# A change to a kernel

A Trainium2 kernel in Tile. Each change is traced through the code before it is run; then its result is given, and at the end why.

## The inputs

From the reference program:

~~~python
D_MODEL = 2048
BATCH = 1
SEQ = 512
DEPTH = 1
D_MIX = D_MODEL
NSA_WIDTH = D_MIX // 2
NSA_HEAD_DIM = 64
NSA_HEADS = NSA_WIDTH // NSA_HEAD_DIM
NSA_KV_HEADS = 4
NSA_GROUP = NSA_HEADS // NSA_KV_HEADS
NSA_KV_WIDTH = NSA_KV_HEADS * NSA_HEAD_DIM
CMP_BLOCK = 32
CMP_STRIDE = 16
CMP_HIDDEN = 4 * NSA_HEAD_DIM
SEL_BLOCK = 64
SEL_TOP = 8
SEL_BONUS = 1.0e4
WINDOW = 512
Q_BLOCK = 128
HGRN_WIDTH = D_MIX - NSA_WIDTH
HGRN_HEAD_DIM = 128
HGRN_HEADS = HGRN_WIDTH // HGRN_HEAD_DIM
HGRN_CHUNK = 64
EPS = 1e-6
NEG_INF = -1e30
IN_SPLITS = [NSA_WIDTH] + [NSA_KV_WIDTH] * 6 + [3 * NSA_HEADS, NSA_WIDTH] + [HGRN_WIDTH] * 4
D_IN = sum(IN_SPLITS)
kernel_name = "hymba_nsa_hgrn2_layer"
_drawn_inputs = setup_inputs
def setup_inputs(seed: int = 0) -> dict:
    key = jax.random.key(seed)
    ks = jax.random.split(key, 16)
    nrm = lambda k, shape, s: jax.random.normal(k, shape, dtype=jnp.float32) * s
    gain = lambda k, shape: 1.0 + nrm(k, shape, 0.02)
    return {
        "x": nrm(ks[0], (BATCH, SEQ, D_MODEL), 1.0),
        "norm_in": gain(ks[1], (DEPTH, D_MODEL)),
        "w_in": nrm(ks[2], (DEPTH, D_MODEL, D_IN), D_MODEL ** -0.5),
        "cmp_pe_k": nrm(ks[3], (DEPTH, CMP_BLOCK, NSA_HEAD_DIM), 0.1),
        "cmp_w1_k": nrm(ks[4], (DEPTH, CMP_BLOCK * NSA_HEAD_DIM, CMP_HIDDEN), (CMP_BLOCK * NSA_HEAD_DIM) ** -0.5),
        "cmp_w2_k": nrm(ks[5], (DEPTH, CMP_HIDDEN, NSA_HEAD_DIM), CMP_HIDDEN ** -0.5),
        "cmp_pe_v": nrm(ks[6], (DEPTH, CMP_BLOCK, NSA_HEAD_DIM), 0.1),
        "cmp_w1_v": nrm(ks[7], (DEPTH, CMP_BLOCK * NSA_HEAD_DIM, CMP_HIDDEN), (CMP_BLOCK * NSA_HEAD_DIM) ** -0.5),
        "cmp_w2_v": nrm(ks[8], (DEPTH, CMP_HIDDEN, NSA_HEAD_DIM), CMP_HIDDEN ** -0.5),
        "lower_bounds": nrm(ks[9], (DEPTH + 1, HGRN_WIDTH), 0.1),
        "nsa_out_norm": gain(ks[10], (DEPTH, NSA_WIDTH)),
        "hgrn_out_norm": gain(ks[11], (DEPTH, HGRN_WIDTH)),
        "w_out": nrm(ks[12], (DEPTH, D_MIX, D_MODEL), D_MIX ** -0.5),
        "final_norm": gain(ks[13], (D_MODEL,)),
    }
def setup_inputs(seed=0):
    import zlib
    import numpy as np
    out = dict(_drawn_inputs(seed))
    spreads = {}
    factors = {'norm_in': 2.769,
     'cmp_pe_k': 8.0,
     'nsa_out_norm': 32.608,
     'hgrn_out_norm': 31.459,
     'final_norm': 7.692,
     'cmp_pe_v': 4.57}
    for name, (base, spread) in spreads.items():
        noise = np.random.default_rng([zlib.crc32(name.encode()), seed]).standard_normal(out[name].shape)
        drawn = base * np.exp(spread * noise) if base else spread * noise
        out[name] = __import__('jax').numpy.asarray(drawn.astype(out[name].dtype))
    for name, factor in factors.items():
        out[name] = (out[name] * factor).astype(out[name].dtype)
    return out
~~~

## The kernel

This version passes the check below. Parts that the changes do not touch are left out, as marked.

~~~python
from contextlib import ExitStack
import numpy as np
import concourse.bass as bass
import concourse.tile as tile
from concourse import mybir
from concourse._compat import with_exitstack
from concourse.masks import make_identity
FP32 = mybir.dt.float32
F32R = mybir.dt.float32r
I32 = mybir.dt.int32
AF = mybir.ActivationFunctionType
ALU = mybir.AluOpType
AX = mybir.AxisListType
P = 128
S = 512
D = 2048
NT = S // P
NK = D // P
HEADS = 16
GROUPS = 4
DH = 64
HH = 8
EPS = 1e-6
BIG = 1e30
WCOLS = 1024
WBUF = 3
NSLAB = 40
PJ = 4
AHEAD = 2
KWB = 4
EVA = "AD"
C_Q, C_KC, C_VC, C_KS, C_VS, C_KW, C_VW, C_GT, C_ZA = 0, 1024, 1280, 1536, 1792, 2048, 2304, 2560, 2608
C_QH, C_FH, C_IH, C_ZH = 3632, 4656, 5680, 6704
@with_exitstack
def hymba_layer(ctx: ExitStack, tc: tile.TileContext, x, norm_in, w_in, pe_k, w1_k, w2_k,
                pe_v, w1_v, w2_v, lower_bounds, nsa_norm, hgrn_norm, w_out, final_norm, out):
    nc = tc.nc
    x2 = x.rearrange("b t d -> (b t) d")
    out2 = out.rearrange("b t d -> (b t) d")
    w_in2 = w_in.rearrange("l d c -> (l d) c")
    w_out2 = w_out.rearrange("l d c -> (l d) c")
    const = ctx.enter_context(tc.tile_pool(name="const", bufs=1))
    big = ctx.enter_context(tc.tile_pool(name="big", bufs=1))
    slab = ctx.enter_context(tc.tile_pool(name="slab", bufs=NSLAB))
    small = ctx.enter_context(tc.tile_pool(name="small", bufs=2))
    psum = ctx.enter_context(tc.tile_pool(name="psum", bufs=1, space=bass.MemoryType.PSUM))
    cnt = [0, 0]
    def nm(s):
        cnt[0] += 1
        return f"{s}_{cnt[0]}"
    def sl(dt=FP32):
        return slab.tile([P, 512], dt, name=nm("s"), tag="s")
    def b8(tag, dt=FP32):
        return big.tile([P, 2048], dt, name=nm(tag), tag=tag, bufs=1)
    def b4(tag, bufs, dt=FP32):
        return big.tile([P, WCOLS], dt, name=nm(tag), tag=tag, bufs=bufs)
    def pj():
        return psum.tile([P, 512], FP32, name=nm("pj"), tag="pj", bufs=PJ)
    def ps_lp():
        return psum.tile([P, 512], FP32, name=nm("lp"), tag="lp", bufs=2)
    def ps_tp():
        return psum.tile([P, 512], FP32, name=nm("tp"), tag="tp", bufs=1)
    def ps_ot():
        return psum.tile([P, 512], FP32, name=nm("ot"), tag="ot", bufs=1)
    def sm(n, tag, dt=FP32, bufs=2):
        return small.tile([P, n], dt, name=nm(tag), tag=tag, bufs=bufs)
    def run(*gens):
        st = [[g, t, 0.0] for g, t in gens]
        while st:
            e = min(st, key=lambda e: e[2] / e[1])
            try:
                c = next(e[0])
                e[2] = max([o[2] / o[1] for o in st if o is not e]) * e[1] + 1e-6 if c is None else e[2] + c
            except StopIteration:
                st.remove(e)
    def chain(*gens):
        for g in gens:
            yield from g
    ident = const.tile([P, P], FP32, name="ident")
    make_identity(nc, ident)
    def rsqrt(ss, n, inv, tag, bufs=2):
        a = sm(n, tag + "a", bufs=bufs)
        nc.vector.tensor_scalar(a, ss, inv, EPS, ALU.mult, ALU.add)
        yi = sm(n, tag + "i", I32, bufs=bufs)
        nc.vector.tensor_scalar(yi, a.bitcast(I32), 1, None, ALU.logical_shift_right)
        nc.vector.tensor_scalar(yi, yi, -1, 0x5F3759DF, ALU.mult, ALU.add)
        y = yi.bitcast(FP32)
        t = sm(n, tag + "t", bufs=bufs)
        for _ in range(3):
            nc.vector.tensor_tensor(t, y, y, ALU.mult)
            nc.vector.tensor_tensor(t, t, a, ALU.mult)
            nc.vector.tensor_scalar(t, t, -0.5, 1.5, ALU.mult, ALU.add)
            nc.vector.tensor_tensor(y, y, t, ALU.mult)
        return y
    xt = [[sl() for _ in range(4)] for _ in range(NT)]
    gain_row = b8("hh0")[0:1, :]
    nc.scalar.dma_start(out=gain_row, in_=norm_in)
    for t in range(NT):
        for c in range(4):
            nc.sync.dma_start(out=xt[t][c], in_=x2[t * P:(t + 1) * P, c * 512:(c + 1) * 512])
    rows = const.tile([48, P], FP32, name="rows")
    nc.scalar.dma_start(out=rows[0:16, :], in_=lower_bounds.rearrange("l (h d) -> (l h) d", d=P))
    nc.scalar.dma_start(out=rows[16:32, :], in_=pe_k.rearrange("l (u i) d -> (l u) (i d)", i=2))
    nc.scalar.dma_start(out=rows[32:48, :], in_=pe_v.rearrange("l (u i) d -> (l u) (i d)", i=2))
    ones_row = const.tile([1, P], FP32, name="ones_row")
    nc.vector.memset(ones_row, 1.0)
    gain_ps = []
    for c in range(4):
        g = pj()
        nc.tensor.matmul(g, ones_row, gain_row[:, c * 512:(c + 1) * 512], start=True, stop=True)
        gain_ps.append(g)
    hT_hi = [b8(f"hh{q}", F32R).rearrange("p (k t) -> p k t", k=4) for q in range(4)]
    hT_lo = [b8(f"hl{q}", F32R).rearrange("p (k t) -> p k t", k=4) for q in range(4)]
    hT = [[q[k // 4][:, k % 4, :] for k in range(NK)] for q in (hT_hi, hT_lo)]
    def split(src_ps, hi, lo):
        nc.scalar.copy(hi, src_ps)
        nc.vector.tensor_tensor(lo, src_ps, hi.bitcast(FP32), ALU.subtract)
    for t in range(NT):
        ss4 = sm(4, "ss4")
        for c in range(4):
            junk = sl()
            nc.scalar.activation(junk, xt[t][c], AF.Square, accum_out=ss4[:, c:c + 1])
        ss = sm(1, "ss")
        nc.vector.tensor_reduce(ss, ss4, AX.X, ALU.add)
        rstd = rsqrt(ss, 1, 1.0 / D, "rx")
        for c in range(4):
            nc.vector.scalar_tensor_tensor(xt[t][c], xt[t][c], rstd, gain_ps[c], ALU.mult, ALU.mult)
            tps = ps_lp()
            for k in range(4):
                nc.tensor.transpose(tps[:, k * P:(k + 1) * P], xt[t][c][:, k * P:(k + 1) * P], ident)
            split(tps.rearrange("p (k t) -> p k t", k=4),
                  hT_hi[c][:, :, t * P:(t + 1) * P], hT_lo[c][:, :, t * P:(t + 1) * P])
    colp = ps_tp()
    nc.tensor.transpose(colp[:, 0:48], rows, ident[0:48, 0:48])
    col = const.tile([P, 48], FP32, name="col")
    nc.vector.tensor_copy(col, colp[:, 0:48])
    lbt = const.tile([P, 4, 8], FP32, name="lbt")
    l0, l1 = col[:, 0:8], col[:, 8:16]
    mx = lbt[:, 0]
    nc.vector.tensor_tensor(mx, l0, l1, ALU.max)
    nc.vector.tensor_tensor(lbt[:, 1], l0, mx, ALU.subtract)
    nc.vector.tensor_tensor(lbt[:, 2], l1, mx, ALU.subtract)
    nc.scalar.activation(lbt[:, 1:3], lbt[:, 1:3], AF.Exp)
    nc.vector.tensor_tensor(lbt[:, 2], lbt[:, 2], lbt[:, 1], ALU.add)
    nc.vector.reciprocal(lbt[:, 2], lbt[:, 2])
    nc.vector.tensor_tensor(lbt[:, 0], lbt[:, 1], lbt[:, 2], ALU.mult)
    lbB, lbA = lbt[:, 1], lbt[:, 3]
    nc.vector.tensor_scalar(lbB, lbt[:, 0], -0.5, 0.5, ALU.mult, ALU.add)
    nc.vector.tensor_scalar(lbA, lbt[:, 0], 0.5, 0.5, ALU.mult, ALU.add)
    dist = const.tile([P, 512], FP32, name="dist")
    nc.gpsimd.iota(dist, pattern=[[-1, 512]], base=384, channel_multiplier=1,
                   allow_small_or_imprecise_dtypes=True)
    mbias = const.tile([P, 512], FP32, name="mbias")
    nc.gpsimd.memset(mbias, 0.0)
    nc.gpsimd.affine_select(out=mbias, in_=mbias, pattern=[[-1, 512]], compare_op=ALU.is_ge,
                            fill=BIG, base=384, channel_multiplier=1)
    distc = const.tile([P, NT, 32], FP32, name="distc")
    nc.gpsimd.iota(distc, pattern=[[P, NT], [-16, 32]], base=-31, channel_multiplier=1,
                   allow_small_or_imprecise_dtypes=True)
    maskc = const.tile([P, NT, 32], FP32, name="maskc")
# ... lines 161 to 163 left out
    keepc = const.tile([P, NT, 32], FP32, name="keepc")
    nc.gpsimd.memset(keepc, 1.0)
    nc.gpsimd.affine_select(out=keepc, in_=keepc, pattern=[[P, NT], [-16, 32]], compare_op=ALU.is_ge,
                            fill=0.0, base=-31, channel_multiplier=1)
    hmf = [sl(), sl()]
    hmask = const.tile([P, 8, 128], I32, name="hmask")
    for m in hmf:
        nc.gpsimd.memset(m, 1.0)
    def window(v, h, step, lo, width):
        nc.gpsimd.affine_select(out=v, in_=v, pattern=[[0, 2], [-step, P // step], [0, h]], compare_op=ALU.is_ge,
                                fill=0.0, base=-lo, channel_multiplier=1)
        nc.gpsimd.affine_select(out=v, in_=v, pattern=[[0, 2], [step, P // step], [0, h]], compare_op=ALU.is_ge,
                                fill=0.0, base=lo + width - 1, channel_multiplier=-1)
    for mi, (h, step, lo, width) in enumerate([(1, 2, 0, 1), (2, 4, 0, 2), (4, 8, 2, 2), (4, 8, 0, 2),
                                               (8, 16, 0, 8), (16, 32, 8, 8), (16, 32, 0, 8)]):
        v = hmf[mi // 4][:, (mi % 4) * P:(mi % 4 + 1) * P]
        window(v.rearrange("p (j b h) -> p j b h", j=2, h=h), h, step, lo, width)
    for i in range(2):
        nc.vector.tensor_copy(hmask[:, 4 * i:4 * i + 4, :].rearrange("p a b -> p (a b)"), hmf[i])
    def load_w(src, k0, kt, c0, c, wt=None):
        raw = b4("raw", WBUF)[:, 0:kt * c].rearrange("p (k c) -> p k c", k=kt)
        nc.sync.dma_start(out=raw, in_=src[k0 * P:(k0 + kt) * P, c0:c0 + c].rearrange("(k p) c -> p k c", p=P))
        if wt is None:
            wt = (b4("whi", WBUF, F32R), b4("wlo", WBUF, F32R))
        hi, lo = [w[:, 0:kt * c].rearrange("p (k c) -> p k c", k=kt) for w in wt]
        nc.scalar.copy(hi, raw)
        nc.vector.tensor_tensor(lo, raw, hi.bitcast(FP32), ALU.subtract)
        return hi, lo
    def proj_fm(acc, c0, c):
        n = c // P
        kt = min(8, WCOLS // c)
        acc += [pj() for _ in range(n)]
        mm = 0.215 * 3
        for k0 in range(0, NK, kt):
            hi, lo = load_w(w_in2, k0, kt, c0, c)
            for j in range(n):
                for k in range(kt):
                    kk = k0 + k
                    hh, hl = hT[0][kk], hT[1][kk]
                    wh, wl = hi[:, k, j * P:(j + 1) * P], lo[:, k, j * P:(j + 1) * P]
                    nc.tensor.matmul(acc[j], wh, hh, start=kk == 0, stop=False)
                    nc.tensor.matmul(acc[j], wh, hl, start=False, stop=False)
                    nc.tensor.matmul(acc[j], wl, hh, start=False, stop=kk == NK - 1)
                    if k % 4 == 3 or k == kt - 1:
                        yield mm * (k % 4 + 1)
    def proj_tm(acc, src, aT, c0, c, done=None):
        kt = WCOLS // c
        while NK % kt:
            kt -= 1
        acc += [pj() for _ in range(NT)]
        mm = 0.215 * 3 * c / 512
        for k0 in range(0, NK, kt):
            hi, lo = load_w(src, k0, kt, c0, c)
            for t in range(NT):
                o = acc[t][:, 0:c]
                for k in range(kt):
                    kk = k0 + k
                    ah, al = aT[0][kk][:, t * P:(t + 1) * P], aT[1][kk][:, t * P:(t + 1) * P]
                    nc.tensor.matmul(o, ah, hi[:, k, :], start=kk == 0, stop=False)
                    nc.tensor.matmul(o, al, hi[:, k, :], start=False, stop=False)
                    nc.tensor.matmul(o, ah, lo[:, k, :], start=False, stop=kk == NK - 1)
                if done is not None and k0 + kt == NK:
                    done(t, acc[t])
                yield mm * kt
    def fm_time(c):
        return NK * 0.215 * 3 * c / P
    kc_hi = const.tile([P, P], F32R, name="kc_hi")
    kc_lo = const.tile([P, P], F32R, name="kc_lo")
    vc_bd = [sl() for _ in range(2)]
    for v in vc_bd:
        nc.gpsimd.memset(v, 0.0)
    def blocks(acc, pcol):
        kv = []
        for j in range(2):
            f = sl()
            nc.scalar.copy(f, acc[j])
            e, o = sl(), sl()
            nc.sync.dma_start(out=e[0:64, :], in_=f[0:64, :])
            nc.sync.dma_start(out=e[64:128, 0:511], in_=f[0:64, 1:512])
            nc.sync.dma_start(out=o[0:64, :], in_=f[64:128, :])
            nc.sync.dma_start(out=o[64:128, 0:511], in_=f[64:128, 1:512])
            kv += [e, o]
        blk = [sl() for _ in range(4)]
        for uq in range(4):
            b4_ = blk[uq].rearrange("p (u g n) -> p u g n", u=4, g=4)
            nc.gpsimd.memset(b4_[:, :, :, 31:32], 0.0)
            pe = col[:, pcol + uq * 4:pcol + uq * 4 + 4].unsqueeze(2).broadcast_to([P, 4, 31])
            for g in range(4):
                src = kv[g].rearrange("p (n u two) -> p u n two", u=8, two=2)
                n0 = uq // 2
                sv = src[:, (uq % 2) * 4:(uq % 2) * 4 + 4, n0:n0 + 31, 0]
                nc.vector.tensor_tensor(b4_[:, :, g, 0:31], sv, pe, ALU.add)
        return blk
    def compress(blk, w1, w2, is_k):
        w1h = []
        for u0 in range(0, 16, 4):
            w = b4("raw", WBUF).rearrange("p (u c) -> p u c", u=4)
            nc.sync.dma_start(out=w, in_=w1[0, u0 * P:(u0 + 4) * P, :].rearrange("(u p) c -> p u c", p=P))
            w1h.append(w)
            if u0 == 0:
                w2t = small.tile([P, 2, DH], FP32, name=nm("w2t"), tag="w2t", bufs=2)
                nc.sync.dma_start(out=w2t, in_=w2[0].rearrange("(f p) d -> p f d", p=P))
                h1p = [ps_lp(), ps_lp()]
            for u in range(u0, u0 + 4):
                for hf in range(2):
                    nc.tensor.matmul(h1p[hf][:, 0:P], w[:, u % 4, hf * P:(hf + 1) * P],
                                     blk[u // 4][:, (u % 4) * P:(u % 4 + 1) * P], start=u == 0, stop=u == 15)
            yield 1.7
        h1 = sl()
        a, b = h1[:, 0:256], h1[:, 256:512]
        for hf in range(2):
            nc.scalar.copy(a[:, hf * P:(hf + 1) * P], h1p[hf][:, 0:P])
        nc.vector.tensor_tensor(b, a, a, ALU.mult)
        nc.vector.tensor_scalar(b, b, 0.044715, 1.0, ALU.mult, ALU.add)
        nc.vector.tensor_tensor(b, b, a, ALU.mult)
        nc.scalar.activation(b, b, AF.Tanh, scale=float(np.sqrt(2.0 / np.pi)))
        nc.vector.scalar_tensor_tensor(b, b, 1.0, a, ALU.add, ALU.mult)
        yield 1.0
        cp = ps_tp()
        if is_k:
            for hf in range(2):
                nc.tensor.matmul(cp[0:64, 0:P], w2t[:, hf, :], b[:, hf * P:(hf + 1) * P],
                                 start=hf == 0, stop=hf == 1)
            nc.scalar.mul(kc_hi[0:64, :], cp[0:64, 0:P], 0.5)
            nc.vector.scalar_tensor_tensor(kc_lo[0:64, :], cp[0:64, 0:P], 0.5, kc_hi[0:64, :].bitcast(FP32),
                                           ALU.mult, ALU.subtract)
            for k in (kc_hi, kc_lo):
                nc.sync.dma_start(out=k[64:128, :].bitcast(FP32), in_=k[0:64, :].bitcast(FP32))
        else:
            for hf in range(2):
                nc.tensor.matmul(cp[:, 0:DH], b[:, hf * P:(hf + 1) * P], w2t[:, hf, :],
                                 start=hf == 0, stop=hf == 1)
            vc = small.tile([P, DH], FP32, name="vc", tag="vc", bufs=1)
            nc.scalar.mul(vc, cp[:, 0:DH], 0.5)
            for g in range(4):
                dst = vc_bd[g // 2][:, (g % 2) * 256:(g % 2 + 1) * 256]
                for r in range(4):
                    nc.sync.dma_start(out=dst[r * 32:(r + 1) * 32, r * DH:(r + 1) * DH],
                                      in_=vc[g * 32:(g + 1) * 32, :])
        yield 0.5
    def split_dma(acc_ps, scale, dsts):
        hi, lo = sl(F32R), sl(F32R)
        if scale == 1.0:
            nc.scalar.copy(hi, acc_ps)
            nc.vector.tensor_tensor(lo, acc_ps, hi.bitcast(FP32), ALU.subtract)
        else:
            nc.scalar.mul(hi, acc_ps, scale)
            nc.vector.scalar_tensor_tensor(lo, acc_ps, scale, hi.bitcast(FP32), ALU.mult, ALU.subtract)
        for dst, half_, part, half in dsts:
            src = (hi, lo)[part]
            nc.sync.dma_start(out=dst[half_ * 64:half_ * 64 + 64, :].bitcast(FP32),
                              in_=src[half * 64:half * 64 + 64, :].bitcast(FP32))
    kd = [[None, None] for _ in range(GROUPS)]
    q2 = [None] * HEADS
    def make_kd(g2, b):
        acc = []
        yield from proj_fm(acc, (C_KS, C_KW)[b] + g2 * P, P)
        if b == 0:
            t = [sl(F32R) for _ in range(4)]
            v = t
        else:
            t = [small.tile([P, 544], F32R, name=nm("kw"), tag="kw", bufs=KWB) for _ in range(4)]
            v = [a[:, 32:544] for a in t]
            for i in range(4):
                g = 2 * g2 + i // 2
                src = (kc_hi, kc_lo)[i % 2]
                nc.gpsimd.tensor_copy(t[i][:, 0:32], src[:, g * 32:(g + 1) * 32].bitcast(FP32))
        split_dma(acc[0], 1.0, [(v[0], 0, 0, 0), (v[0], 1, 0, 0), (v[1], 0, 1, 0), (v[1], 1, 1, 0),
                                (v[2], 0, 0, 1), (v[2], 1, 0, 1), (v[3], 0, 1, 1), (v[3], 1, 1, 1)])
        kd[2 * g2][b], kd[2 * g2 + 1][b] = t[0:2], t[2:4]
    def make_q(p):
        acc = []
        yield from proj_fm(acc, C_Q + p * P, P)
        qe, qo = sl(F32R), sl(F32R)
        split_dma(acc[0], -DH ** -0.5, [(qe, 0, 0, 0), (qe, 1, 1, 0), (qo, 0, 0, 1), (qo, 1, 1, 1)])
        q2[2 * p], q2[2 * p + 1] = qe, qo
    v_tok = [sl() for _ in range(NT)]
    gates = const.tile([P, NT, 48], FP32, name="gates")
    def vs_done(t, acc):
        nc.scalar.copy(v_tok[t][:, 0:256], acc[:, 0:256])
    def vw_done(t, acc):
        nc.scalar.copy(v_tok[t][:, 256:512], acc[:, 0:256])
        nc.scalar.activation(gates[:, t, :], acc[:, 256:304], AF.Tanh, scale=0.5)
        nc.vector.tensor_scalar(gates[:, t, :], gates[:, t, :], 0.5, 0.5, ALU.mult, ALU.add)
    o_nsa = [None] * 8
    ycs = {}
    def slope(h):
        return float(np.float32(2.0 ** (-8.0 * (h + 1) / 16)))
    def head_setup(h):
        g, r = h // 4, h % 4
        if h % 2 == 0:
            o_nsa[h // 2] = sl()
        if r == 0:
            ycs[g] = sl()
        yv = ycs[g].rearrange("p (i r n) -> p i r n", i=4, r=4)[:, :, r, :]
        nc.gpsimd.tensor_scalar(yv, distc, slope(h), None, ALU.mult)
        nc.gpsimd.tensor_tensor(yv, yv, maskc, ALU.add)
        bias = sl()
        nc.vector.scalar_tensor_tensor(bias, dist, slope(h), mbias, ALU.mult, ALU.add)
        return {"h": h, "yv": yv, "bias": bias, "ls": sm(8, "ls", bufs=3), "pt": [[None] * 3 for _ in range(2)]}
    def scores(e, i, b):
        h, yv = e["h"], e["yv"]
# ... lines 366 to 392 left out
        tps = ps_tp()
# ... lines 394 to 408 left out
        for dst, src in parts:
# ... lines 410 to 446 left out
    def attention():
        units = [(h, i, b) for h in range(HEADS) for i in range(NT) for b in range(2)]
        es, ys_, late = {}, {}, []
        def step(gen):
            return next(gen, None)
        for u in range(len(units) + AHEAD):
            if u < len(units):
                h, i, b = units[u]
                while q2[h] is None or kd[h // 4][b] is None:
                    yield None
                if h not in es:
                    es[h] = head_setup(h)
                ys_[u] = scores(es[h], i, b)
                yield (0.24, 0.24, 0.33, 0.44)[i]
            v = u - AHEAD
            if v >= 0:
                h, i, b = units[v]
                flip(es[h], i, b, ys_.pop(v))
                yield 0.11 * (i + 1)
                if late:
                    c = next(late[0], None)
                    if c is None:
                        late.pop(0)
                    else:
                        yield c
                if b == 1 and i % 2 == 1:
                    weigh(es[h], i)
                    yield 0.7 * i
                    if i == 3:
                        late.append(head_out(es.pop(h)))
                        if h % 4 == 3:
                            late.append(attn_cmp(h // 4))
        for g in late:
            yield from g
# ... lines 481 to 487 left out
        nc.scalar.activation(yc, yc, AF.Exp, scale=-1.0)
# ... lines 489 to 498 left out
        tps = ps_tp()
# ... lines 500 to 515 left out
    o_h = [None] * HH
    def hgrn_head(hh, x0, f, vt):
        k, qp = sl(), sl()
        nc.vector.tensor_scalar(f, f, lbB[:, hh:hh + 1], lbA[:, hh:hh + 1], ALU.mult, ALU.add)
        nc.vector.tensor_scalar(k, f, -1.0, 1.0, ALU.mult, ALU.add)
        for jp in range(2):
# ... lines 522 to 527 left out
        def tot():
            nb = 512 // lv["h"]
            return lv["t"][:, lv["off"]:lv["off"] + nb].rearrange("p (b two) -> p b two", two=2)
        def halves(a, h, side):
            return a.rearrange("p (b two h) -> p b two h", two=2, h=h)[:, :, side, :]
        def right2(a, jp, h):
            return a[:, jp * 256:(jp + 1) * 256].rearrange("p (j b two h) -> p j b two h",
                                                           j=2, two=2, h=h)[:, :, :, 1, :]
        def bc(col_, h):
            return col_.unsqueeze(2).broadcast_to([P, 256 // h, h])
        def up_q():
            h = lv["h"]
            v = halves(qp, h, 1)
            nc.vector.tensor_tensor(v, v, bc(tot()[:, :, 0], h), ALU.mult)
        def up_k():
            h = lv["h"]
            v = halves(k, h, 0)
            nc.vector.tensor_tensor(v, v, bc(tot()[:, :, 1], h), ALU.mult)
        def up_t():
            h = lv["h"]
            tv = tot()
            nb = 512 // h
            off = 0 if h == 1 else lv["off"] + nb
            nc.vector.tensor_tensor(tt[:, off:off + nb // 2], tv[:, :, 0], tv[:, :, 1], ALU.mult)
            lv.update(t=tt, off=off, h=2 * h)
# ... lines 553 to 569 left out
        for jp in range(2):
# ... lines 571 to 634 left out
        def att(j, i):
            if i == j:
                return dg[:, j * P:(j + 1) * P]
            if j == 0:
                return sa[:, (i - 1) * P:i * P]
            if j == 1:
                return sb[:, (i - 2) * P:(i - 1) * P]
            return sa[:, 384:512]
        for i in range(NT):
            for j in range(i + 1):
                nc.tensor.matmul(op[:, i * P:(i + 1) * P], att(j, i), vt[j // 2][:, (j % 2) * 256 + (hh % 2) * P:
                                                                               (j % 2) * 256 + (hh % 2) * P + P],
                                 start=j == 0, stop=j == i)
        o = sl()
        nc.scalar.copy(o, op)
        o_h[hh] = o
        yield 2.2
    hq, hf_, hv = {}, {}, {}
    def hgrn_proj(c):
        v2 = [sl(), sl()]
        hv[c] = v2
        def done(t, acc):
            nc.scalar.copy(v2[t // 2][:, (t % 2) * 256:(t % 2 + 1) * 256], acc[:, 0:256])
        yield from proj_tm([], w_in2, hT, C_IH + c * 256, 256, done)
        hq[c], hf_[c] = [], []
        acc = []
        yield from proj_fm(acc, C_QH + c * 256, 256)
        for a in range(2):
            x0 = [sl()[:, 0:384].rearrange("p (j c) -> p j c", j=2) for _ in range(2)]
            for jp in range(2):
                nc.scalar.copy(x0[jp][:, :, 0:P], acc[a][:, jp * 256:(jp + 1) * 256].rearrange("p (j t) -> p j t", j=2))
            hq[c].append(x0)
        acc = []
        yield from proj_fm(acc, C_FH + c * 256, 256)
        for a in range(2):
            f = sl()
            nc.scalar.activation(f, acc[a], AF.Tanh, scale=0.5)
            hf_[c].append(f)
    mT = [[], []]
    def gate_chunk(zc, o_list, nh, gain, g0, sz):
        gb = sl()
        nc.sync.dma_start(out=gb, in_=gain[0:1, g0:g0 + 512].partition_broadcast(P))
        nh4 = 4 * nh
        ss = sm(4 * nh4, "oss")
        for a, o in enumerate(o_list):
            sq = sl()
            nc.scalar.activation(sq, o, AF.Square)
            nc.vector.tensor_reduce(ss[:, a * nh4:(a + 1) * nh4], sq.rearrange("p (a d) -> p a d", a=nh4),
                                    AX.X, ALU.add)
        rstd = rsqrt(ss, 4 * nh4, nh / P, "ro")
        yield 1.0
        for a, o in enumerate(o_list):
            ov = o.rearrange("p (a d) -> p a d", a=nh4)
            nc.vector.tensor_tensor(ov, ov, rstd[:, a * nh4:(a + 1) * nh4].unsqueeze(2).broadcast_to([P, nh4, P // nh]),
                                    ALU.mult)
            ow = o.rearrange("p (i d) -> p i d", i=4)
            nc.gpsimd.tensor_tensor(ow, ow, gb[:, a * P:(a + 1) * P].unsqueeze(1).broadcast_to([P, 4, P]), ALU.mult)
            yield 1.0
        if zc < 2:
            m = [[sl(F32R) for _ in range(4)] for _ in range(2)]
        else:
            m = [[t[:, k * 512:(k + 1) * 512] for k in range(4)]
                 for t in (b8(f"hh{zc - 2}", F32R), b8(f"hl{zc - 2}", F32R))]
        mT[0].extend(m[0])
        mT[1].extend(m[1])
        for t in range(NT):
            for a, o in enumerate(o_list):
                ow = o[:, t * P:(t + 1) * P]
                nc.vector.scalar_tensor_tensor(ow, ow, 0.5, sz[t][:, a * P:(a + 1) * P], ALU.mult, ALU.mult)
            yield 1.0
        for a, o in enumerate(o_list):
            tps = ps_tp()
            for i in range(NT):
                nc.tensor.transpose(tps[:, i * P:(i + 1) * P], o[:, i * P:(i + 1) * P], ident)
            split(tps, m[0][a], m[1][a])
            yield 1.0
    def z_proj(c0, sz):
        def done(t, acc):
            th = sl()
            nc.scalar.activation(th, acc, AF.Tanh, scale=0.5)
            nc.vector.scalar_tensor_tensor(th, th, 1.0, acc, ALU.add, ALU.mult)
            sz.append(th)
        yield from proj_tm([], w_in2, hT, c0, 512, done)
    KC, VC = [], []
    run((proj_tm([], w_in2, hT, C_VS, 256, vs_done), 1))
    run((proj_tm([], w_in2, hT, C_VW, 304, vw_done), 1))
    run((proj_fm(KC, C_KC, 256), 1))
    kblk = blocks(KC, 16)
    run((proj_fm(VC, C_VC, 256), 21), (compress(kblk, w1_k, w2_k, True), 10))
    vblk = blocks(VC, 32)
    run((chain(make_kd(0, 0), make_kd(0, 1), make_q(0)), 31), (compress(vblk, w1_v, w2_v, False), 10))
    fill = [make_q(1), make_q(2), make_kd(1, 0), make_q(3), make_kd(1, 1)] + [make_q(p) for p in range(4, 8)]
    run((attention(), 145), (chain(*fill, hgrn_proj(0)), 156))
    sz = [[] for _ in range(4)]
    for c in range(4):
        heads = chain(*[hgrn_head(2 * c + a, hq[c][a], hf_[c][a], hv[c]) for a in range(2)])
        if c < 3:
            run((heads, 19), (hgrn_proj(c + 1), 62))
        else:
            run((heads, 19), (z_proj(C_ZA, sz[0]), 41))
    run((z_proj(C_ZA + 512, sz[1]), 41), (gate_chunk(0, o_nsa[0:4], 2, nsa_norm, 0, sz[0]), 20))
    run((z_proj(C_ZH, sz[2]), 41), (gate_chunk(1, o_nsa[4:8], 2, nsa_norm, 512, sz[1]), 20))
    run((z_proj(C_ZH + 512, sz[3]), 41), (gate_chunk(2, o_h[0:4], 1, hgrn_norm, 0, sz[2]), 20))
    run((gate_chunk(3, o_h[4:8], 1, hgrn_norm, 512, sz[3]), 1))
    ys = [[None] * 4 for _ in range(NT)]
    yss = const.tile([P, NT, 4], FP32, name="yss")
    def out_done(c):
        def done(t, acc):
            y = sl()
            nc.sync.dma_start(out=y, in_=x2[t * P:(t + 1) * P, c * 512:(c + 1) * 512])
            nc.vector.tensor_tensor(y, y, acc, ALU.add)
            junk = sl()
            nc.scalar.activation(junk, y, AF.Square, accum_out=yss[:, t, c:c + 1])
            ys[t][c] = y
        return done
    for c in range(4):
        run((proj_tm([], w_out2, mT, c * 512, 512, out_done(c)), 1))
    fns = []
    for c in range(4):
        f = sl()
        nc.sync.dma_start(out=f, in_=final_norm.unsqueeze(0)[:, c * 512:(c + 1) * 512].partition_broadcast(P))
        fns.append(f)
    for t in range(NT):
        ss = sm(1, "ss")
        nc.vector.tensor_reduce(ss, yss[:, t, :], AX.X, ALU.add)
        rstd = rsqrt(ss, 1, 1.0 / D, "rx")
        for c in range(4):
            y = ys[t][c]
            nc.vector.scalar_tensor_tensor(y, y, rstd, fns[c], ALU.mult, ALU.mult)
            nc.sync.dma_start(out=out2[t * P:(t + 1) * P, c * 512:(c + 1) * 512], in_=y)
_INS = ["x", "norm_in", "w_in", "cmp_pe_k", "cmp_w1_k", "cmp_w2_k", "cmp_pe_v", "cmp_w1_v", "cmp_w2_v",
        "lower_bounds", "nsa_out_norm", "hgrn_out_norm", "w_out", "final_norm"]
_OUTS = [((1, S, D), "float32")]
def kernel(**inputs):
    import concourse.bacc as _bacc
    from concourse.bass_utils import run_bass_kernel_spmd as _run
    nc = _bacc.Bacc("TRN2", target_bir_lowering=False, num_devices=1)
    arrays, args = {}, []
    for name in _INS:
        a = np.ascontiguousarray(inputs[name])
        arrays[f"in_{name}_dram"] = a
        args.append(nc.dram_tensor(f"in_{name}_dram", a.shape, mybir.dt.from_np(a.dtype), kind="ExternalInput").ap())
    for i, (shape, dtype) in enumerate(_OUTS):
        dt = mybir.dt.from_np(np.dtype(dtype))
        args.append(nc.dram_tensor(f"out_{i}_dram", shape, dt, kind="ExternalOutput").ap())
    with tile.TileContext(nc) as tc:
        hymba_layer(tc, *args)
    r = _run(nc, [arrays], core_ids=[0])
    return r.results[0]["out_0_dram"]
~~~

## The check

Each version is built for the chip and then run in the instruction-level simulator with its race detector on. The run must end, and the outputs must be finite and agree with the reference within bounds. A version can fail by a data race, a semaphore race, a deadlock, NaN or inf, wrong values, a read of memory that it has not written, or a refusal by the build. The simulator fills memory that was never written with NaN and refuses most reads of bytes that still belong to an earlier tile. Tile gives a tile its slot at its first write; tiles of one tag take their slots in the order in which the code first writes them, while other ready work may be reordered; a deadlock over slots is found when the kernel is built.

## Change 1, to the kernel above

~~~diff
--- before.py
+++ after.py
@@ -23,8 +23,8 @@
 EPS = 1e-6
 BIG = 1e30
 WCOLS = 1024
-WBUF = 3
-NSLAB = 40
+WBUF = 10
+NSLAB = 38
 PJ = 4
 AHEAD = 2
 KWB = 4
@@ -92,50 +92,61 @@
             nc.vector.tensor_scalar(t, t, -0.5, 1.5, ALU.mult, ALU.add)
             nc.vector.tensor_tensor(y, y, t, ALU.mult)
         return y
-    xt = [[sl() for _ in range(4)] for _ in range(NT)]
-    gain_row = b8("hh0")[0:1, :]
-    nc.scalar.dma_start(out=gain_row, in_=norm_in)
-    for t in range(NT):
-        for c in range(4):
+    rows = const.tile([64, P], FP32, name="rows")
+    nc.scalar.dma_start(out=rows[0:16, :], in_=norm_in.rearrange("l (k d) -> (l k) d", d=P))
+    nc.scalar.dma_start(out=rows[16:32, :], in_=lower_bounds.rearrange("l (h d) -> (l h) d", d=P))
+    nc.scalar.dma_start(out=rows[32:48, :], in_=pe_k.rearrange("l (u i) d -> (l u) (i d)", i=2))
+    nc.scalar.dma_start(out=rows[48:64, :], in_=pe_v.rearrange("l (u i) d -> (l u) (i d)", i=2))
+    def load_raw(src, k0, kt, c0, c):
+        raw = b4("w", WBUF)[:, 0:kt * c].rearrange("p (k c) -> p k c", k=kt)
+        nc.sync.dma_start(out=raw, in_=src[k0 * P:(k0 + kt) * P, c0:c0 + c].rearrange("(k p) c -> p k c", p=P))
+        return raw
+    xt = [[None] * 4 for _ in range(NT)]
+    first_w = []
+    for c in range(4):
+        for t in range(NT):
+            xt[t][c] = sl()
             nc.sync.dma_start(out=xt[t][c], in_=x2[t * P:(t + 1) * P, c * 512:(c + 1) * 512])
-    rows = const.tile([48, P], FP32, name="rows")
-    nc.scalar.dma_start(out=rows[0:16, :], in_=lower_bounds.rearrange("l (h d) -> (l h) d", d=P))
-    nc.scalar.dma_start(out=rows[16:32, :], in_=pe_k.rearrange("l (u i) d -> (l u) (i d)", i=2))
-    nc.scalar.dma_start(out=rows[32:48, :], in_=pe_v.rearrange("l (u i) d -> (l u) (i d)", i=2))
-    ones_row = const.tile([1, P], FP32, name="ones_row")
-    nc.vector.memset(ones_row, 1.0)
-    gain_ps = []
-    for c in range(4):
-        g = pj()
-        nc.tensor.matmul(g, ones_row, gain_row[:, c * 512:(c + 1) * 512], start=True, stop=True)
-        gain_ps.append(g)
-    hT_hi = [b8(f"hh{q}", F32R).rearrange("p (k t) -> p k t", k=4) for q in range(4)]
-    hT_lo = [b8(f"hl{q}", F32R).rearrange("p (k t) -> p k t", k=4) for q in range(4)]
-    hT = [[q[k // 4][:, k % 4, :] for k in range(NK)] for q in (hT_hi, hT_lo)]
+        first_w.append(load_raw(w_in2, 4 * c, 4, C_KC, 256))
+    colp = ps_tp()
+    nc.tensor.transpose(colp[:, 0:64], rows, ident[0:64, 0:64])
+    col = const.tile([P, 64], FP32, name="col")
+    nc.vector.tensor_copy(col, colp[:, 0:64])
+    hT = [[], []]
+    for q in range(4):
+        for part, tag in enumerate(("hh", "hl")):
+            v = b8(f"{tag}{q}", F32R).rearrange("p (k t) -> p k t", k=4)
+            hT[part] += [v[:, k, :] for k in range(4)]
     def split(src_ps, hi, lo):
         nc.scalar.copy(hi, src_ps)
         nc.vector.tensor_tensor(lo, src_ps, hi.bitcast(FP32), ALU.subtract)
-    for t in range(NT):
-        ss4 = sm(4, "ss4")
-        for c in range(4):
+    def x_quad(c):
+        for k in range(4):
+            kk = 4 * c + k
+            tps = ps_lp()
+            for t in range(NT):
+                nc.tensor.transpose(tps[:, t * P:(t + 1) * P], xt[t][c][:, k * P:(k + 1) * P], ident)
+            g = col[:, kk:kk + 1]
+            nc.scalar.mul(hT[0][kk], tps, g)
+            nc.vector.scalar_tensor_tensor(hT[1][kk], tps, g, hT[0][kk].bitcast(FP32), ALU.mult, ALU.subtract)
+    ss_in = const.tile([P, NT, 4], FP32, name="ss_in")
+    def x_squares(c):
+        for t in range(NT):
             junk = sl()
-            nc.scalar.activation(junk, xt[t][c], AF.Square, accum_out=ss4[:, c:c + 1])
-        ss = sm(1, "ss")
-        nc.vector.tensor_reduce(ss, ss4, AX.X, ALU.add)
-        rstd = rsqrt(ss, 1, 1.0 / D, "rx")
-        for c in range(4):
-            nc.vector.scalar_tensor_tensor(xt[t][c], xt[t][c], rstd, gain_ps[c], ALU.mult, ALU.mult)
-            tps = ps_lp()
-            for k in range(4):
-                nc.tensor.transpose(tps[:, k * P:(k + 1) * P], xt[t][c][:, k * P:(k + 1) * P], ident)
-            split(tps.rearrange("p (k t) -> p k t", k=4),
-                  hT_hi[c][:, :, t * P:(t + 1) * P], hT_lo[c][:, :, t * P:(t + 1) * P])
-    colp = ps_tp()
-    nc.tensor.transpose(colp[:, 0:48], rows, ident[0:48, 0:48])
-    col = const.tile([P, 48], FP32, name="col")
-    nc.vector.tensor_copy(col, colp[:, 0:48])
+            nc.scalar.activation(junk, xt[t][c], AF.Square, accum_out=ss_in[:, t, c:c + 1])
+    rs = const.tile([P, 2, NT], FP32, name="rs")
+    rs_bc = const.tile([P, 512], FP32, name="rs_bc")
+    def x_norm():
+        ss = sm(NT, "ss")
+        nc.vector.tensor_reduce(ss, ss_in, AX.X, ALU.add)
+        nc.vector.tensor_copy(rs[:, 0, :], rsqrt(ss, NT, 1.0 / D, "rx"))
+        nc.vector.tensor_scalar(rs[:, 1, :], rs[:, 0, :], 0.5, None, ALU.mult)
+        bp = ps_tp()
+        for t in range(NT):
+            nc.tensor.transpose(bp[:, t * P:(t + 1) * P], rs[:, 0, t:t + 1].broadcast_to([P, P]), ident)
+        nc.scalar.copy(rs_bc, bp)
     lbt = const.tile([P, 4, 8], FP32, name="lbt")
-    l0, l1 = col[:, 0:8], col[:, 8:16]
+    l0, l1 = col[:, 16:24], col[:, 24:32]
     mx = lbt[:, 0]
     nc.vector.tensor_tensor(mx, l0, l1, ALU.max)
     nc.vector.tensor_tensor(lbt[:, 1], l0, mx, ALU.subtract)
@@ -180,22 +191,24 @@
         window(v.rearrange("p (j b h) -> p j b h", j=2, h=h), h, step, lo, width)
     for i in range(2):
         nc.vector.tensor_copy(hmask[:, 4 * i:4 * i + 4, :].rearrange("p a b -> p (a b)"), hmf[i])
-    def load_w(src, k0, kt, c0, c, wt=None):
-        raw = b4("raw", WBUF)[:, 0:kt * c].rearrange("p (k c) -> p k c", k=kt)
-        nc.sync.dma_start(out=raw, in_=src[k0 * P:(k0 + kt) * P, c0:c0 + c].rearrange("(k p) c -> p k c", p=P))
+    def load_w(src, k0, kt, c0, c, wt=None, raw=None):
+        if raw is None:
+            raw = load_raw(src, k0, kt, c0, c)
         if wt is None:
-            wt = (b4("whi", WBUF, F32R), b4("wlo", WBUF, F32R))
+            wt = (b4("w", WBUF, F32R), b4("w", WBUF, F32R))
         hi, lo = [w[:, 0:kt * c].rearrange("p (k c) -> p k c", k=kt) for w in wt]
         nc.scalar.copy(hi, raw)
         nc.vector.tensor_tensor(lo, raw, hi.bitcast(FP32), ALU.subtract)
         return hi, lo
-    def proj_fm(acc, c0, c):
+    def proj_fm(acc, c0, c, raws=None, before=None):
         n = c // P
         kt = min(8, WCOLS // c)
         acc += [pj() for _ in range(n)]
         mm = 0.215 * 3
         for k0 in range(0, NK, kt):
-            hi, lo = load_w(w_in2, k0, kt, c0, c)
+            if before is not None:
+                before(k0 // kt)
+            hi, lo = load_w(w_in2, k0, kt, c0, c, raw=raws and raws[k0 // kt])
             for j in range(n):
                 for k in range(kt):
                     kk = k0 + k
@@ -236,7 +249,7 @@
         kv = []
         for j in range(2):
             f = sl()
-            nc.scalar.copy(f, acc[j])
+            nc.vector.tensor_tensor(f, acc[j], rs_bc, ALU.mult)
             e, o = sl(), sl()
             nc.sync.dma_start(out=e[0:64, :], in_=f[0:64, :])
             nc.sync.dma_start(out=e[64:128, 0:511], in_=f[0:64, 1:512])
@@ -257,7 +270,7 @@
     def compress(blk, w1, w2, is_k):
         w1h = []
         for u0 in range(0, 16, 4):
-            w = b4("raw", WBUF).rearrange("p (u c) -> p u c", u=4)
+            w = b4("w", WBUF).rearrange("p (u c) -> p u c", u=4)
             nc.sync.dma_start(out=w, in_=w1[0, u0 * P:(u0 + 4) * P, :].rearrange("(u p) c -> p u c", p=P))
             w1h.append(w)
             if u0 == 0:
@@ -302,13 +315,10 @@
                                       in_=vc[g * 32:(g + 1) * 32, :])
         yield 0.5
     def split_dma(acc_ps, scale, dsts):
-        hi, lo = sl(F32R), sl(F32R)
-        if scale == 1.0:
-            nc.scalar.copy(hi, acc_ps)
-            nc.vector.tensor_tensor(lo, acc_ps, hi.bitcast(FP32), ALU.subtract)
-        else:
-            nc.scalar.mul(hi, acc_ps, scale)
-            nc.vector.scalar_tensor_tensor(lo, acc_ps, scale, hi.bitcast(FP32), ALU.mult, ALU.subtract)
+        f, hi, lo = sl(), sl(F32R), sl(F32R)
+        nc.vector.scalar_tensor_tensor(f, acc_ps, scale, rs_bc, ALU.mult, ALU.mult)
+        nc.scalar.copy(hi, f)
+        nc.vector.tensor_tensor(lo, f, hi.bitcast(FP32), ALU.subtract)
         for dst, half_, part, half in dsts:
             src = (hi, lo)[part]
             nc.sync.dma_start(out=dst[half_ * 64:half_ * 64 + 64, :].bitcast(FP32),
@@ -340,10 +350,10 @@
     v_tok = [sl() for _ in range(NT)]
     gates = const.tile([P, NT, 48], FP32, name="gates")
     def vs_done(t, acc):
-        nc.scalar.copy(v_tok[t][:, 0:256], acc[:, 0:256])
+        nc.scalar.mul(v_tok[t][:, 0:256], acc[:, 0:256], rs[:, 0, t:t + 1])
     def vw_done(t, acc):
-        nc.scalar.copy(v_tok[t][:, 256:512], acc[:, 0:256])
-        nc.scalar.activation(gates[:, t, :], acc[:, 256:304], AF.Tanh, scale=0.5)
+        nc.scalar.mul(v_tok[t][:, 256:512], acc[:, 0:256], rs[:, 0, t:t + 1])
+        nc.scalar.activation(gates[:, t, :], acc[:, 256:304], AF.Tanh, scale=rs[:, 1, t:t + 1])
         nc.vector.tensor_scalar(gates[:, t, :], gates[:, t, :], 0.5, 0.5, ALU.mult, ALU.add)
     o_nsa = [None] * 8
     ycs = {}
@@ -654,7 +664,7 @@
         v2 = [sl(), sl()]
         hv[c] = v2
         def done(t, acc):
-            nc.scalar.copy(v2[t // 2][:, (t % 2) * 256:(t % 2 + 1) * 256], acc[:, 0:256])
+            nc.scalar.mul(v2[t // 2][:, (t % 2) * 256:(t % 2 + 1) * 256], acc[:, 0:256], rs[:, 0, t:t + 1])
         yield from proj_tm([], w_in2, hT, C_IH + c * 256, 256, done)
         hq[c], hf_[c] = [], []
         acc = []
@@ -662,13 +672,16 @@
         for a in range(2):
             x0 = [sl()[:, 0:384].rearrange("p (j c) -> p j c", j=2) for _ in range(2)]
             for jp in range(2):
-                nc.scalar.copy(x0[jp][:, :, 0:P], acc[a][:, jp * 256:(jp + 1) * 256].rearrange("p (j t) -> p j t", j=2))
+                cs = slice(jp * 256, (jp + 1) * 256)
+                nc.vector.tensor_tensor(x0[jp][:, :, 0:P], acc[a][:, cs].rearrange("p (j t) -> p j t", j=2),
+                                        rs_bc[:, cs].rearrange("p (j t) -> p j t", j=2), ALU.mult)
             hq[c].append(x0)
         acc = []
         yield from proj_fm(acc, C_FH + c * 256, 256)
         for a in range(2):
             f = sl()
-            nc.scalar.activation(f, acc[a], AF.Tanh, scale=0.5)
+            nc.vector.tensor_tensor(f, acc[a], rs_bc, ALU.mult)
+            nc.scalar.activation(f, f, AF.Tanh, scale=0.5)
             hf_[c].append(f)
     mT = [[], []]
     def gate_chunk(zc, o_list, nh, gain, g0, sz):
@@ -700,7 +713,8 @@
         for t in range(NT):
             for a, o in enumerate(o_list):
                 ow = o[:, t * P:(t + 1) * P]
-                nc.vector.scalar_tensor_tensor(ow, ow, 0.5, sz[t][:, a * P:(a + 1) * P], ALU.mult, ALU.mult)
+                nc.vector.scalar_tensor_tensor(ow, ow, rs[:, 1, t:t + 1], sz[t][:, a * P:(a + 1) * P],
+                                               ALU.mult, ALU.mult)
             yield 1.0
         for a, o in enumerate(o_list):
             tps = ps_tp()
@@ -711,18 +725,20 @@
     def z_proj(c0, sz):
         def done(t, acc):
             th = sl()
-            nc.scalar.activation(th, acc, AF.Tanh, scale=0.5)
+            nc.scalar.activation(th, acc, AF.Tanh, scale=rs[:, 1, t:t + 1])
             nc.vector.scalar_tensor_tensor(th, th, 1.0, acc, ALU.add, ALU.mult)
             sz.append(th)
         yield from proj_tm([], w_in2, hT, c0, 512, done)
     KC, VC = [], []
-    run((proj_tm([], w_in2, hT, C_VS, 256, vs_done), 1))
-    run((proj_tm([], w_in2, hT, C_VW, 304, vw_done), 1))
-    run((proj_fm(KC, C_KC, 256), 1))
-    kblk = blocks(KC, 16)
+    run((proj_fm(KC, C_KC, 256, first_w, x_quad), 1))
+    for c in range(4):
+        x_squares(c)
+    x_norm()
+    kblk = blocks(KC, 32)
     run((proj_fm(VC, C_VC, 256), 21), (compress(kblk, w1_k, w2_k, True), 10))
-    vblk = blocks(VC, 32)
-    run((chain(make_kd(0, 0), make_kd(0, 1), make_q(0)), 31), (compress(vblk, w1_v, w2_v, False), 10))
+    vblk = blocks(VC, 48)
+    run((proj_tm([], w_in2, hT, C_VS, 256, vs_done), 21), (compress(vblk, w1_v, w2_v, False), 10))
+    run((chain(proj_tm([], w_in2, hT, C_VW, 304, vw_done), make_kd(0, 0), make_kd(0, 1), make_q(0)), 1))
     fill = [make_q(1), make_q(2), make_kd(1, 0), make_q(3), make_kd(1, 1)] + [make_q(p) for p in range(4, 8)]
     run((attention(), 145), (chain(*fill, hgrn_proj(0)), 156))
     sz = [[] for _ in range(4)]
@@ -738,6 +754,7 @@
     run((gate_chunk(3, o_h[4:8], 1, hgrn_norm, 512, sz[3]), 1))
     ys = [[None] * 4 for _ in range(NT)]
     yss = const.tile([P, NT, 4], FP32, name="yss")
+    fns = []
     def out_done(c):
         def done(t, acc):
             y = sl()
@@ -745,23 +762,54 @@
             nc.vector.tensor_tensor(y, y, acc, ALU.add)
             junk = sl()
             nc.scalar.activation(junk, y, AF.Square, accum_out=yss[:, t, c:c + 1])
+            (nc.vector if c == 3 else nc.gpsimd).tensor_tensor(y, y, fns[c], ALU.mult)
             ys[t][c] = y
         return done
-    for c in range(4):
-        run((proj_tm([], w_out2, mT, c * 512, 512, out_done(c)), 1))
-    fns = []
-    for c in range(4):
+    def last_weights(lo, hi):
+        for i in range(lo, hi):
+            if i < 4:
+                if i % 2 == 0:
+                    pair = b8(f"hh{2 + i // 2}", F32R), b8(f"hl{2 + i // 2}", F32R)
+                wt = [a[:, (i % 2) * 1024:(i % 2 + 1) * 1024] for a in pair]
+            else:
+                wt = None
+            last_w.append(load_w(w_out2, 2 * i, 2, 1536, 512, wt))
+            yield 1.0
+    def last_chunk():
+        for t in range(NT):
+            acc = pj()
+            for k in range(NK):
+                ah, al = mT[0][k][:, t * P:(t + 1) * P], mT[1][k][:, t * P:(t + 1) * P]
+                hi, lo = [w[:, k % 2, :] for w in last_w[k // 2]]
+                nc.tensor.matmul(acc, ah, hi, start=k == 0, stop=False)
+                nc.tensor.matmul(acc, al, hi, start=False, stop=False)
+                nc.tensor.matmul(acc, ah, lo, start=False, stop=k == NK - 1)
+            out_done(3)(t, acc)
+            ss = sm(1, "yt")
+            nc.vector.tensor_reduce(ss, yss[:, t, :], AX.X, ALU.add)
+            rstd = rsqrt(ss, 1, 1.0 / D, "ry")
+            for c in range(4):
+                y = ys[t][c]
+                if c % 2:
+                    nc.vector.tensor_scalar(y, y, rstd, None, ALU.mult)
+                else:
+                    nc.scalar.mul(y, y, rstd)
+                nc.sync.dma_start(out=out2[t * P:(t + 1) * P, c * 512:(c + 1) * 512], in_=y)
+    last_w = []
+    for c in range(3):
         f = sl()
         nc.sync.dma_start(out=f, in_=final_norm.unsqueeze(0)[:, c * 512:(c + 1) * 512].partition_broadcast(P))
         fns.append(f)
-    for t in range(NT):
-        ss = sm(1, "ss")
-        nc.vector.tensor_reduce(ss, yss[:, t, :], AX.X, ALU.add)
-        rstd = rsqrt(ss, 1, 1.0 / D, "rx")
-        for c in range(4):
-            y = ys[t][c]
-            nc.vector.scalar_tensor_tensor(y, y, rstd, fns[c], ALU.mult, ALU.mult)
-            nc.sync.dma_start(out=out2[t * P:(t + 1) * P, c * 512:(c + 1) * 512], in_=y)
+        p = proj_tm([], w_out2, mT, c * 512, 512, out_done(c))
+        if c < 2:
+            run((p, 1))
+        else:
+            f = sl()
+            nc.sync.dma_start(out=f, in_=final_norm.unsqueeze(0)[:, 1536:2048].partition_broadcast(P))
+            fns.append(f)
+            run((p, 41), (last_weights(0, 4), 5))
+            run((last_weights(4, 8), 1))
+    last_chunk()
 _INS = ["x", "norm_in", "w_in", "cmp_pe_k", "cmp_w1_k", "cmp_w2_k", "cmp_pe_v", "cmp_w1_v", "cmp_w2_v",
         "lower_bounds", "nsa_out_norm", "hgrn_out_norm", "w_out", "final_norm"]
 _OUTS = [((1, S, D), "float32")]
~~~

### Trace

1. The diff in order.
   - Constants: `WBUF` 3→10 (one tag "w" replaces raw/whi/wlo), `NSLAB` 40→38.
   - Prologue: `rows`/`col` widen to 64, holding gains 0-15, bounds 16-31, pe_k 32-47, pe_v 48-63. `load_raw` and `first_w` are new. `x_quad` (tag lp), `x_squares`, `x_norm` (tag tp), `rs`, `rs_bc` and `ss_in` are new; `gain_ps` and `ones_row` go.
   - `load_w` gains `raw` and `proj_fm` gains `raws`/`before`; compress uses tag "w".
   - The row scale moves to `blocks`, `split_dma`, `vs_done`, `vw_done`, `hgrn_proj`, `z_proj` and `gate_chunk`.
   - The order of the first projections changes.
   - Tail: `fns` comes earlier, `last_weights` uses hh2/hl2/hh3/hl3 and tag w, and `last_chunk` is new.

2. Space, in bytes.
   - Big: 8 × 8192 + 10 × 4096 = 106496. Slabs: 38 × 2048 = 77824. Together 184320, the same as before (65536 + 36864 + 81920).
   - Printed const tiles: ident 512, rows 512, col 256, lbt 128, dist and mbias 4096, distc/maskc/keepc 1536, hmask 4096, kc 1024, gates 768, yss 64, ss_in 64, rs 32, rs_bc 2048 = 15136.
   - Printed small tiles: kw 8704, w2t 1024, vc 256, ls 96, oss 256, ro 768; rx, ss, ry and yt are near 512 if padded to 32 bytes. That is 11616.
   - Total 211072 against about 208 KiB (the usable figure in the Trainium skill's SBUF page). About 1.8 KB remain for small tiles in left-out lines. The printed tiles fit; the unseen ones are unknown.

3. PSUM: pj 4 + lp 2 + tp 1 + ot 1 = 8 banks, unchanged. `colp`, then `bp`, then `cp` take the single tp bank in turn. `x_quad` is finished in code before compress takes both lp tiles.

4. Is each column index right? `x_quad` reads `col[:, kk:kk + 1]` for kk 0..15, the gains. `l0, l1` read 16:24 and 24:32. `blocks(KC, 32)` and `blocks(VC, 48)` reach columns 47 and 63. All are written by the copy of `colp[:, 0:64]`.

5. First projection: c=256 gives kt=4, so k0 = 0, 4, 8, 12. `before(k0 // kt)` runs `x_quad(0..3)` and `raws[k0 // kt]` matches `load_raw(w_in2, 4 * c, 4, C_KC, 256)`. At k0=0, hT[0..3] are written before the matmuls that read them; at k0=12, 12..15 are. The "w" tiles are four raws, then hi/lo pairs: 4+2, with ten slots. `xt` is not overwritten, so `x_squares` sums the original x.

6. Does `bp` hold the right broadcast? The input is `rs[:, 0, t:t + 1].broadcast_to([P, P])`, in[p, j] = rs[p]. Its transpose gives out[j, p] = rs[p], so column t*128+p carries token p's scale on every partition. The stride-0 free dimension keeps dim 0 as the partition step; input and identity are both fp32 in SBUF. The tensor engine page bounds the column step for FWL at -1,023 to 1,024, but fp32 gets no FWL. The Trainium skill does not otherwise forbid step 0. A small residual remains.

7. Is the scale applied exactly once everywhere? K/V compress: `rs_bc` in `blocks`. Selected and window K, and q: `split_dma`. Token-major V: `rs[:, 0, t:t+1]`, tokens on partitions. Gates: Tanh with scale 0.5·rstd. HGRN q and f: `rs_bc`; i: `rs`. For z: tanh(0.5·rstd·acc), then (th+1)·acc lacks rstd, and `gate_chunk` multiplies by `rs[:, 1]` = 0.5·rstd. Every column group of w_in is covered. For the split, lo is the fp32 product minus the rounded hi, so precision holds.

8. Order of `rs_bc`: `x_norm` is emitted before `blocks(KC)`, the first reader. `ss_in` [P,4,4] reduces to [P,4], all 16 accumulator columns written by `x_squares`. `rsqrt` is called with n=4 and its result copied out of the rotating tag.

9. Operands: `scalar_tensor_tensor(hT[1][kk], tps, g, ...)` has one PSUM tensor plus an SBUF pointer scalar. `rs_bc` beside `acc` is one PSUM, one SBUF. The GpSimd product in `out_done` has y and fns, both SBUF. ScalarE takes per-partition scale pointers.

10. Projections reordered: `make_kd(0, 1)` reads kc_hi/kc_lo after compress K. `v_tok` halves come from VS and VW, both before attention. Column 511 of e/o is still unwritten on partitions 64-127; the largest read is 31·16+14 = 510.

11. Tag "w" at the tail. `last_weights(0, 4)` places hi/lo in halves of hh2/hl2 and hh3/hl3, whose hT readers ended with the last `z_proj`. mT chunks 2 and 3 use hh0/hl0 and hh1/hl1, so no clash. `last_weights(4, 8)` keeps 8 tiles: at i=7 live are 6 + raw + hi + lo = 9 of 10. `last_chunk` needs no further "w" slot, so no cycle.

12. Slabs at the tail: mT 16, ys 12, fns 4 = 32, plus y and junk = 34 of 38. After t=0 four ys are released. In the gate phase with zc=1: o 4, o_h 8, mT 8, sz 4+4, gb 1 = 29 before the splits; each split adds two and frees one after sz[1] is gone. Both fit.

13. Slabs during attention. `split_dma` adds f, which is freed once hi and lo exist. `make_kd(1, 1)` near head 5 waits on kw slots until head 7, holding hi and lo as before. Counted: v_tok 4, vc_bd 2, kd 6, q up to 5, o_nsa 4, ycs 2, bias 2, hi/lo 2 = 27, leaving 11 for pt and score tiles. scores, flip, weigh, head_out and attn_cmp are partly left out. `pt` has at most 6 entries and AHEAD=2 suggests about 3 score tiles, so 36 is plausible. Unclosed, but no printed line reaches 38.

14. Tail values: Square of y lands in yss before `tensor_tensor(y, y, fns[c])` overwrites y, ordered as WAR by Tile. `fns[c]` exists when `out_done(c)` runs, `fns[3]` before `last_chunk`. The output is y·gain·rstd. `last_w` is bound before its generators run, with entries k//2 = 0..7 and half k%2.

15. Weighing: no certain fault. Open points are slab pressure in attention with two fewer slots (a build deadlock) and the space margin of about 1.8 KB. The riskiest new access is the tail's "w" set, closed by 9 live of `WBUF = 10`. Forecast: it passes.

Verdict before the run: it passes the check (chance of passing: 77 in 100).

### Result

The version passed the check.

## Why change 1 passed

A near version deadlocked:

~~~text
DeadlockException: Deadlock detected!
Tile pj_1789_9687 (needed by I-9688, InstMatmult from kernel.py::786) is waiting for a slot of tag 'pj' of pool 'psum' (bufs=4); all of that tag's slots are held by pj_1733_9375, pj_1734_9376, pj_1735_9377, pj_1736_9378.
Tile w_1777_9606 (needed by I-9608, InstTensorTensor from kernel.py::201) is waiting for a slot of tag 'w' of pool 'big' (bufs=10); all of that tag's slots are held by w_1758_9503, w_1759_9504, w_1761_9527, w_1762_9528, w_1767_9563, w_1768_9564, w_1773_9593, w_1774_9594, w_1775_9603, w_1776_9605.
If the tiles on a line above must be live at the same time, raise bufs= for their tag or give some of them another tag.
[cut]
~~~

From that version to this one:

~~~diff
--- before.py
+++ after.py
@@ -766,7 +766,6 @@
             ys[t][c] = y
         return done
-    def last_weights():
-        res = []
-        for i in range(8):
+    def last_weights(lo, hi):
+        for i in range(lo, hi):
             if i < 4:
                 if i % 2 == 0:
@@ -775,7 +774,6 @@
             else:
                 wt = None
-            res.append(load_w(w_out2, 2 * i, 2, 1536, 512, wt))
+            last_w.append(load_w(w_out2, 2 * i, 2, 1536, 512, wt))
             yield 1.0
-        last_w.extend(res)
     def last_chunk():
         for t in range(NT):
@@ -810,5 +808,6 @@
             nc.sync.dma_start(out=f, in_=final_norm.unsqueeze(0)[:, 1536:2048].partition_broadcast(P))
             fns.append(f)
-            run((p, 41), (last_weights(), 10))
+            run((p, 41), (last_weights(0, 4), 5))
+            run((last_weights(4, 8), 1))
     last_chunk()
 _INS = ["x", "norm_in", "w_in", "cmp_pe_k", "cmp_w1_k", "cmp_w2_k", "cmp_pe_v", "cmp_w1_v", "cmp_w2_v",
~~~

The fragile place is the tail's shared tag `w` with `WBUF = 10`. For c = 2, `proj_tm` loads eight k-blocks, and each `load_w` needs raw, hi and lo. For i >= 4, `last_weights` also puts hi and lo in `w`, and only `last_chunk` reads them. Four such pairs hold 8 slots, leaving 2, while another `load_w` needs 3.

The near version ran all eight loads beside the projection, `run((p, 41), (last_weights(), 10))`. Its message shows ten `w` tiles held and `w_1777_9606`, needed by an InstTensorTensor (the lo write), waiting. That is likely four pairs plus the projection's raw and hi; the message does not name the owners. The projection could not finish, so its four accumulators kept `pj`, and `pj_1789_9687`, likely `last_chunk`'s, waited too.

Here only `last_weights(0, 4)` runs beside `p`. Its hi and lo lie in hh2/hl2/hh3/hl3, so it takes just a passing raw from `w`. `run((last_weights(4, 8), 1))` comes after every load of `p`. At i = 7 it needs 6 + 3 = 9 slots, and earlier pairs are released by matmuls that wait on none of these.

The rule, from the code and the message: tiles held for a later phase plus the transient set of any load written afterwards that this phase waits for must fit the tag's slots.

The trace in hindsight. The forecast was right. Step 11 decided it: hi and lo of the first four loads sit in the retired hT tiles, and 9 of 10 `w` slots are live at i = 7. It did not say why that count excludes the projection's tiles, namely that `last_weights(4, 8)` is run after `p`; this order is what the near version lacked. Step 13 rested on left-out lines (scores, flip, weigh, head_out, attn_cmp) and step 2 on unseen small tiles; the pass settles that 38 slabs and the space suffice in the build. It also settles step 6's stride-0 transpose input for the build and simulator; on a chip it is not run.

To carry over. When weights for a later phase are prefetched from a tag that a running projection also uses, add the tiles held until that phase to the raw, hi and lo of the projection's next load, and check in code order that the sum fits the tag's `bufs`.
